# A change to a kernel

A Trainium2 kernel in raw Bass for eight cores. Each change is traced through the code before it is run; then its result is given, and at the end why.

## The inputs

From the reference program:

~~~python
D_MODEL = 1024
BATCH = 8
SEQ = 4096
DEPTH = 1
MIX_WIDTH = D_MODEL
ATT_HEAD_DIM = 64
ATT_HEADS = (MIX_WIDTH // 2) // ATT_HEAD_DIM
ATT_KV_HEADS = max(1, ATT_HEADS // 4)
ATT_GROUP = ATT_HEADS // ATT_KV_HEADS
ATT_SCALE = ATT_HEAD_DIM ** -0.5
WINDOW = 128
BLOCK = WINDOW
N_BUCKETS = 32
MAX_DISTANCE = 128
HG_DK = 128
HG_DV = 128
HG_HEADS = (MIX_WIDTH // 2) // HG_DV
CHUNK = 64
N_EXPERTS = 32
TOP_K = 4
D_FF = D_MODEL
SWIGLU_LIMIT = 7.0
SWIGLU_ALPHA = 1.702
EPS = 1e-5
ATT_Q = ATT_HEADS * ATT_HEAD_DIM
ATT_KV = ATT_KV_HEADS * ATT_HEAD_DIM
HG_K = HG_HEADS * HG_DK
HG_V = HG_HEADS * HG_DV
OUT_IN = ATT_Q + HG_V
IN_SIZES = (ATT_Q, ATT_KV, ATT_KV, HG_K, HG_K, HG_V, HG_V)
IN_COLS = sum(IN_SIZES)
IN_SPLITS = tuple(sum(IN_SIZES[:j + 1]) for j in range(len(IN_SIZES) - 1))
kernel_name = 'hymba_swa_sink_hgrn2_moe_adaln'
def setup_inputs(seed: int = 0) -> dict:
    key = jax.random.key(seed)
    ks = jax.random.split(key, 24)
    f32 = jnp.float32
    L = DEPTH
    def nrm(k, shape, scale):
        return scale * jax.random.normal(k, shape, f32)
    return {
        'x': nrm(ks[0], (BATCH, SEQ, D_MODEL), 1.0),
        'c': nrm(ks[1], (BATCH, D_MODEL), 1.0),
        'w_ada': nrm(ks[2], (L, D_MODEL, 6 * D_MODEL), 0.5 * D_MODEL ** -0.5),
        'b_ada': nrm(ks[3], (L, 6 * D_MODEL), 0.02),
        'g_mix': 1.0 + nrm(ks[4], (L, D_MODEL), 0.02),
        'w_in': nrm(ks[5], (L, D_MODEL, IN_COLS), D_MODEL ** -0.5),
        'b_in': nrm(ks[6], (L, IN_COLS), 0.02),
        'attn_sinks': nrm(ks[7], (L, ATT_HEADS), 0.5),
        'rel_bias': nrm(ks[8], (N_BUCKETS, ATT_HEADS), 0.5),
        'hg_lb': nrm(ks[9], (L + 1, HG_K), 1.0),
        'hg_norm_w': 1.0 + nrm(ks[10], (L, HG_DV), 0.02),
        'w_out': nrm(ks[11], (L, OUT_IN, D_MODEL), OUT_IN ** -0.5),
        'b_out': nrm(ks[12], (L, D_MODEL), 0.02),
        'g_ffn': 1.0 + nrm(ks[13], (L, D_MODEL), 0.02),
        'w_router': nrm(ks[14], (L, D_MODEL, N_EXPERTS), D_MODEL ** -0.5),
        'b_router': nrm(ks[15], (L, N_EXPERTS), 0.01),
        'w_gate_up': nrm(ks[16], (L, N_EXPERTS, D_MODEL, 2 * D_FF), D_MODEL ** -0.5),
        'b_gate_up': nrm(ks[17], (L, N_EXPERTS, 2 * D_FF), 0.02),
        'w_down': nrm(ks[18], (L, N_EXPERTS, D_FF, D_MODEL), D_FF ** -0.5),
        'b_down': nrm(ks[19], (L, N_EXPERTS, D_MODEL), 0.02),
        'g_final': 1.0 + nrm(ks[20], (D_MODEL,), 0.02),
    }
~~~

## The kernel

This version passes the check below. Parts that the changes do not touch are left out, as marked.

~~~python
import contextlib
import math
import numpy as np
import concourse.bass as bass
import concourse.mybir as mybir
from concourse.bass_utils import run_bass_kernel_spmd
F32 = mybir.dt.float32
BF16 = mybir.dt.bfloat16
AF = mybir.ActivationFunctionType
ALU = mybir.AluOpType
AX = mybir.AxisListType
D = 1024
NE = 32
EPS = 1e-5
ATT_SCALE = 64 ** -0.5
IN_COLS = 2816
NEG = -30000.0
PV_C, PV_GMIX, PV_GFFN, PV_BADA, PV_BIN, PV_BQ, PV_LB, PV_NW, PV_SINK, PV_BGU = 0, 8, 16, 24, 72, 94, 98, 106, 107, 111
NPV = PV_BGU + 512
TT = 256
STRIDE = 4096 + TT
NS = TT // 128
MAXT = 4 * 4096 // TT + NE // 2
HHALF = D // 2
I32 = mybir.dt.int32
U32 = mybir.dt.uint32
class _Op:
    __slots__ = ("stream", "fn", "dma", "deps", "sig", "tok", "after", "ns", "lat", "act_set", "n", "path")
OP_NS = {"pe": 230, "act": 620, "dve": 700, "pool": 1270, "sp": 80}
LAT_NS = {"pe": 250, "act": 180, "dve": 120, "pool": 180, "sp": 0}
class Sched:
    STREAMS = ("pe", "act", "dve", "pool", "sp")
    def __init__(self):
        self.ops = {s: [] for s in self.STREAMS}
        self.last_write = {}
        self.readers = {}
        self.dma_counts = {}
        self.last_dma = {}
        self.recorded = []
    def add(self, stream, fn, r=(), w=(), dma=None, ns=None, lat=None, act_set=None):
        op = _Op()
        op.ns = ns if ns is not None else (950 if stream == "pool" and dma else OP_NS[stream])
        op.lat = lat if lat is not None else (4000 if dma else LAT_NS[stream])
        op.act_set, op.n = act_set, len(self.recorded)
        self.recorded.append(op)
        op.stream, op.fn, op.dma, op.sig, op.tok = stream, fn, dma is not None, False, None
        pr = [x for x in r if x.startswith("pb")]
        if pr:
# ... lines 49 to 51 left out
        for x in r:
            d = self.last_write.get(x)
            if d is not None:
                deps[id(d)] = (d, True)
        for x in w:
            d = self.last_write.get(x)
            if d is not None and id(d) not in deps:
                deps[id(d)] = (d, False)
            for rd in self.readers.get(x, ()):
# ... lines 61 to 63 left out
        op.after = [d for d, raw in deps.values()]
# ... lines 65 to 101 left out
        free = {s: 0 for s in self.STREAMS}
# ... lines 103 to 149 left out
    def emit(self, nc, es, tag):
        for s in self.STREAMS:
            c = 0
            for op in self.ops[s]:
                if not op.dma and op.sig:
                    c += 1
                    op.tok = (("eng", s), c)
        keys = [("eng", s) for s in self.STREAMS] + [("dma", k) for k in self.dma_counts]
        sems = {}
        for k in keys:
            sems[k] = es.enter_context(nc.semaphore("%s_%s_%s" % (tag, k[0], k[1])))
        with nc.Block() as block:
            sched = self
            def run_stream(s, eng):
                waited = {}
                for op in sched.ops[s]:
                    need = {}
                    for d in op.deps:
                        k, v = d.tok
                        if k[0] == "dma" and k[1].startswith("T:"):
                            v = sched.dma_counts[k[1]]
                        if need.get(k, 0) < v:
                            need[k] = v
                    for k, v in need.items():
                        if waited.get(k, 0) < v:
                            eng.wait_ge(sems[k], v)
                            waited[k] = v
                    ins = op.fn(eng)
                    if op.dma:
                        ins.then_inc(sems[op.tok[0]], 16)
                    elif op.sig:
                        ins.then_inc(sems[op.tok[0]], 1)
                if s == "sp":
                    for k, c in sched.dma_counts.items():
                        if waited.get(("dma", k), 0) < c:
                            eng.wait_ge(sems[("dma", k)], c)
            @block.tensor
            def _(e):
                run_stream("pe", e)
            @block.scalar
            def _(e):
                run_stream("act", e)
            @block.vector
            def _(e):
                run_stream("dve", e)
            @block.gpsimd
            def _(e):
                run_stream("pool", e)
            @block.sync
            def _(e):
                run_stream("sp", e)
def moe(nc, keep, gt2bc, AB, pv, identb, cnt, w_gu, w_dn, hs, ys):
    with contextlib.ExitStack() as es:
        def sb(name, shape, dt=F32):
            return es.enter_context(nc.sbuf_tensor(name, list(shape), dt))
        def sem(name):
            return keep.enter_context(nc.semaphore("m_" + name))
        NW = 3
        WG = [sb("WG%d" % i, [128, 8, 2 * D], BF16) for i in range(NW)]
        WD = [sb("WD%d" % i, [128, 8, D], BF16) for i in range(NW)]
        hrow = sb("hrow", [128, NS, D], BF16)
        hTm = sb("hTm", [128, 8, TT], BF16)
        aTm = sb("aTm", [128, 8, TT], BF16)
        GB = sb("GB", [128, 2, TT])
        UB = sb("UB", [128, 3, TT])
        SB_ = sb("SB", [128, 2, TT])
        XB = sb("XB", [128, 2, TT])
        Y = sb("Y", [128, NS, D])
        ZT = sb("ZT", [128, HHALF], BF16)
        PG = [es.enter_context(nc.psum_tensor("pg%d" % i, [128, 512], F32)) for i in range(2)]
        PT = [es.enter_context(nc.psum_tensor("pt%d" % i, [128, 4, TT], BF16)) for i in range(2)]
        PD = [es.enter_context(nc.psum_tensor("pd%d" % i, [128, 512], F32)) for i in range(2 * NS)]
        zr, hld, hfree, hTr, tr_, gur, guf, gr, sgr, dv, actr, dr, yr, yst, wf = [
            sem(n) for n in ("zr", "hld", "hfree", "hTr", "tr", "gur", "guf", "gr", "sgr", "dv", "actr", "dr", "yr", "yst", "wf")]
        wl, wd, fl = [[sem("%s%d" % (n, i)) for i in range(NW)] for n in ("wl", "wd", "fl")]
        def take(e, s, n=1):
            e.wait_ge(s, n).then_inc(s, -n)
        def free(e, v):
            h = v.val
            if isinstance(h, bass.RegisterHandles):
                h = h.handles[0]
            e.free_register(h)
        def each_tile(e, regs, ex, body):
            for reg, c in zip(regs, (NE + ex, 2 * NE + ex)):
                e.reg_load(reg, cnt[0:1, c:c + 1])
            with e.If_ne(regs[0], 0):
                with e.Fori(0, regs[0]) as i:
                    body(NS)
                free(e, i)
            e.end_ifs()
            with e.If_ne(regs[1], 0):
                body(1)
            e.end_ifs()
        def counts(e):
            return e.alloc_register("nfull"), e.alloc_register("nhalf")
        with nc.Block() as block:
            @block.sync
            def _(e):
                regs = counts(e)
                n = e.alloc_register("nrows")
                row = e.alloc_register("row")
                frow = e.alloc_register("frow")
                def rows_at(reg, w, act):
                    v = e.snap(reg, min_val=0, max_val=NE * STRIDE - w)
                    for hsj, c0, c1 in hs:
                        act(hsj[bass.DynSlice(v, w), :], c0, c1)
                    vc = e.get_value_cache()
                    free(e, vc.lookup(v * HHALF))
                    free(e, vc.lookup(v * HHALF * 2))
                    free(e, v)
                def fill(ex):
                    e.reg_load(n, cnt[0:1, ex:ex + 1])
                    e.reg_add(frow, n, ex * STRIDE)
                    rows_at(frow, 128, lambda ap, c0, c1: e.dma_start(out=ap, in_=ZT[:, :]).then_inc(fl[ex % NW], 16))
                def load(ns):
                    take(e, hfree)
                    rows_at(row, ns * 128, lambda ap, c0, c1: e.dma_start(
                        out=hrow[:, 0:ns, c0:c1], in_=ap.rearrange("(s p) c -> p s c", p=128)).then_inc(hld, 16))
                    e.reg_add(row, row, ns * 128)
                e.wait_ge(zr, 1)
                for ex in range(NW):
                    fill(ex)
                for ex in range(NE):
                    e.wait_ge(fl[ex % NW], 32 * (ex // NW + 1))
                    e.reg_mov(row, ex * STRIDE)
                    each_tile(e, regs, ex, load)
                    if ex + NW < NE:
                        fill(ex + NW)
                take(e, hfree)
                for hsj, c0, c1 in hs:
                    e.dma_start(out=hrow[:, 0, c0:c1], in_=hsj[0:128, :]).then_inc(hld, 16)
            def transposes(e):
                take(e, hld, 32)
                for sub in range(NS):
                    for kc in range(8):
                        ins = e.transpose(out=PT[kc // 4][:, kc % 4, sub * 128:(sub + 1) * 128], in_=hrow[:, sub, kc * 128:(kc + 1) * 128], identity=identb[:, :])
                ins.then_inc(tr_, 1)
            @block.tensor
            def _(e):
                regs = counts(e)
                e.wait_ge(zr, 1)
                transposes(e)
                for ex in range(NE):
                    W, WDs = WG[ex % NW], WD[ex % NW]
                    def body(ns):
                        w = ns * 128
                        take(e, hTr)
                        for c in range(8):
                            take(e, guf)
                            for gu in range(2):
                                for kc in range(8):
                                    ins = e.matmul(PG[c % 2][:, gu * w:(gu + 1) * w], lhsT=W[:, kc, c * 256 + gu:c * 256 + 256:2], rhs=hTm[:, kc, 0:w],
                                                   start=(kc == 0), stop=(kc == 7))
                            ins.then_inc(gur, 1)
                        transposes(e)
                        for kc in range(8):
                            take(e, actr)
                            for sub in range(ns):
                                for dh in range(2):
                                    ins = e.matmul(PD[sub * 2 + dh][:, :], lhsT=aTm[:, kc, sub * 128:(sub + 1) * 128],
                                                   rhs=WDs[:, kc, dh * 512:(dh + 1) * 512], start=(kc == 0), stop=(kc == 7))
                        ins.then_inc(dr, 1)
                    e.wait_ge(wl[ex % NW], 64 * (ex // NW + 1))
                    e.wait_ge(wd[ex % NW], 32 * (ex // NW + 1))
                    each_tile(e, regs, ex, body)
            def evict_T(e):
                take(e, tr_)
                for kc in range(8):
                    ins = e.activation(out=hTm[:, kc, :], in_=PT[kc // 4][:, kc % 4, :], func=AF.Identity,
                                       scale=AB[:, 16 + kc:17 + kc], bias=AB[:, 24 + kc:25 + kc])
                ins.then_inc(hTr, 1)
                e.sem_inc(hfree, 1)
            @block.scalar
            def _(e):
                regs = counts(e)
                row = e.alloc_register("yrow")
                e.reg_mov(row, 0)
                e.sem_inc(hfree, 1)
                evict_T(e)
                def body(ns):
                    w = ns * 128
                    for c in range(8):
                        take(e, gr)
                        e.activation(out=SB_[:, c % 2, 0:w], in_=GB[:, c % 2, 0:w], func=AF.Sigmoid, scale=1.702).then_inc(sgr, 1)
                    evict_T(e)
                    take(e, yr)
                    v = e.snap(row, min_val=0, max_val=MAXT * TT - w)
                    e.dma_start(out=ys[bass.DynSlice(v, w), :].rearrange("(s p) c -> p s c", p=128), in_=Y[:, 0:ns, :]).then_inc(yst, 16)
                    vc = e.get_value_cache()
                    free(e, vc.lookup(v * D))
                    free(e, vc.lookup(v * D * 4))
                    free(e, v)
                    e.reg_add(row, row, w)
                for ex in range(NE):
                    each_tile(e, regs, ex, body)
                e.wait_ge(yst, 16)
            @block.vector
            def _(e):
                regs = counts(e)
                e.sem_inc(guf, 2)
                e.sem_inc(yst, 16)
                for ex in range(NE):
                    def body(ns):
                        w = ns * 128
                        def mul_sig(c):
                            take(e, sgr)
                            e.tensor_tensor(out=XB[:, c % 2, 0:w], in0=GB[:, c % 2, 0:w], in1=SB_[:, c % 2, 0:w], op=ALU.mult).then_inc(dv, 1)
                        def act_out(c):
                            take(e, dv)
                            e.scalar_tensor_tensor(out=aTm[:, c, 0:w], in0=UB[:, c % 3, 0:w], scalar=8.0, in1=XB[:, c % 2, 0:w],
                                                   op0=ALU.min, op1=ALU.mult).then_inc(actr, 1)
                        for c in range(8):
                            bc = PV_BGU + ex * 16 + c * 2
                            if c >= 2:
                                act_out(c - 2)
                            take(e, gur)
                            e.tensor_scalar(GB[:, c % 2, 0:w], PG[c % 2][:, 0:w], pv[:, bc:bc + 1], 7.0, op0=ALU.add, op1=ALU.min).then_inc(gr, 1)
                            e.tensor_scalar(UB[:, c % 3, 0:w], PG[c % 2][:, w:2 * w], pv[:, bc + 1:bc + 2], -6.0, op0=ALU.add, op1=ALU.max).then_inc(guf, 1)
                            if c >= 1:
                                mul_sig(c - 1)
                        mul_sig(7)
                        act_out(6)
                        act_out(7)
                        take(e, yst, 16)
                        take(e, dr)
                        for sub in range(ns):
                            for dh in range(2):
                                ins = e.tensor_tensor(out=Y[:, sub, dh * 512:(dh + 1) * 512], in0=PD[sub * 2 + dh][:, :],
                                                      in1=gt2bc[:, dh * 512:(dh + 1) * 512], op=ALU.mult)
                        ins.then_inc(yr, 1)
                    each_tile(e, regs, ex, body)
                    e.sem_inc(wf, 1)
            @block.gpsimd
            def _(e):
                def load_w(ex):
                    b = ex % NW
                    for q in range(4):
                        e.dma_start(out=WG[b][:, 2 * q:2 * q + 2, :],
                                    in_=w_gu[ex, q * 256:(q + 1) * 256, :].rearrange("(k p) n -> p k n", p=128)).then_inc(wl[b], 16)
                    for q in range(2):
                        e.dma_start(out=WD[b][:, 4 * q:4 * q + 4, :],
                                    in_=w_dn[ex, q * 512:(q + 1) * 512, :].rearrange("(k p) n -> p k n", p=128)).then_inc(wd[b], 16)
                e.memset(hrow[:, 1, :], 0.0)
                e.memset(ZT[:, :], 0.0).then_inc(zr, 1)
                for ex in range(NE):
                    if ex >= NW:
                        e.wait_ge(wf, ex - NW + 1)
                    load_w(ex)
def final(nc, keep, acc, ys, gfin, W4a, IDa, POSa, adj, iota_e, out, SEQ):
    S = Sched()
    NB = 5
    NG = 5
    NT = SEQ // 128
    with contextlib.ExitStack() as es:
        def sb(name, shape, dt=F32):
            return es.enter_context(nc.sbuf_tensor(name, list(shape), dt))
        XF = sb("XF", [128, NB, D])
        G = sb("G", [128, NG * 4, D])
        OF = sb("OF", [128, 2, D])
        SQ = sb("SQf", [128, D], BF16)
        gfbc = sb("gfbc", [128, D])
        st = sb("st", [128, 3 * NB])
        OH = sb("OHf", [128, 4 * (NT - 1), NE])
        PF = sb("PF", [128, NT, 4])
        PI = sb("PI", [128, NT, 4], I32)
        S.add("sp", lambda e: e.dma_start(out=gfbc[:, :], in_=gfin.partition_broadcast(128)), w=["gf"], dma="gf")
        def rows_of(t0, t1):
            n4 = 4 * (t1 - t0)
            oh = OH[:, 0:n4, :]
            ida, pf, pi, pos = [a[:, t0:t1, :].rearrange("p t k -> p (t k)") for a in (IDa, PF, PI, POSa)]
            pin = ["PI%d" % t for t in range(t0, t1)]
            S.add("dve", lambda e: e.tensor_tensor(out=oh, in0=iota_e.unsqueeze(1).to_broadcast([128, n4, NE]),
                                                   in1=ida.unsqueeze(2).to_broadcast([128, n4, NE]), op=ALU.is_equal), w=["OH"])
            S.add("dve", lambda e: e.tensor_tensor(out=oh, in0=oh, in1=adj[:, :].unsqueeze(1).to_broadcast([128, n4, NE]), op=ALU.mult),
                  r=["OH"], w=["OH"])
            S.add("dve", lambda e: e.tensor_reduce(out=pf, in_=oh, axis=AX.X, op=ALU.add), r=["OH"], w=["PF"])
            S.add("dve", lambda e: e.tensor_tensor(out=pi, in0=pf, in1=pos, op=ALU.add), r=["PF"], w=pin)
        def load(t):
            b = t % NB
            S.add("sp", lambda e: e.dma_start(out=XF[:, b, :], in_=acc[t * 128:(t + 1) * 128, :]), w=["X%d" % b], dma="x%d" % b)
        def gather(t):
            for k in range(4):
                gk = (t % NG) * 4 + k
                S.add("pool", lambda e, k=k, gk=gk: e.indirect_dma_start(out=G[:, gk, :], out_offset=None, in_=ys,
                                                                         in_offset=bass.IndirectOffsetOnAxis(ap=PI[:, t, k:k + 1], axis=0)),
                      r=["PI%d" % t], w=["G%d" % gk], dma="g%d" % gk)
        def combine(t):
            b = t % NB
            ss, rs, rstd = st[:, 3 * b:3 * b + 1], st[:, 3 * b + 1:3 * b + 2], st[:, 3 * b + 2:3 * b + 3]
            for k in range(4):
                gk = (t % NG) * 4 + k
                S.add("dve", lambda e, k=k, gk=gk: e.scalar_tensor_tensor(out=XF[:, b, :], in0=G[:, gk, :], scalar=W4a[:, t, k:k + 1],
                                                                          in1=XF[:, b, :], op0=ALU.mult, op1=ALU.add),
                      r=["G%d" % gk, "X%d" % b], w=["X%d" % b])
            S.add("act", lambda e: e.activation(out=SQ[:, :], in_=XF[:, b, :], func=AF.Square, accum_out=ss), r=["X%d" % b], w=["SQ", "ss%d" % b])
            S.add("act", lambda e: e.activation(out=rs, in_=ss, func=AF.Ln, scale=1.0 / D, bias=EPS), r=["ss%d" % b], w=["rs%d" % b])
            S.add("act", lambda e: e.activation(out=rstd, in_=rs, func=AF.Exp, scale=-0.5), r=["rs%d" % b], w=["rt%d" % b])
        def finish(t):
            b, o = t % NB, t % 2
            rstd = st[:, 3 * b + 2:3 * b + 3]
            S.add("dve", lambda e: e.scalar_tensor_tensor(out=OF[:, o, :], in0=XF[:, b, :], scalar=rstd, in1=gfbc[:, :], op0=ALU.mult, op1=ALU.mult),
                  r=["X%d" % b, "rt%d" % b, "gf"], w=["O%d" % o])
            S.add("act", lambda e: e.dma_start(out=out[t * 128:(t + 1) * 128, :], in_=OF[:, o, :]), r=["O%d" % o], w=["out%d" % t], dma="o%d" % o)
        rows_of(0, 1)
        rows_of(1, NT)
        for t in range(min(NB, NT)):
            load(t)
        for t in range(min(NG, NT)):
            gather(t)
        for t in range(NT):
            combine(t)
            if t + NG < NT:
                gather(t + NG)
            if t >= 1:
                finish(t - 1)
                if t - 1 + NB < NT:
                    load(t - 1 + NB)
        finish(NT - 1)
        S.emit(nc, keep, "f")
def build(SEQ=4096):
    nc = bass.Bass("TRN2", target_bir_lowering=False)
    NGRP = SEQ // 1024
    def din(name, shape):
        return nc.dram_tensor(name, list(shape), F32, kind="ExternalInput").ap()
# ... lines 474 to 482 left out
    cst = din("cst", [128, 640])
    cst2 = din("cst2", [128, 256])
    w_out = din("w_out", [D, D])
    w_router = din("w_router", [D, NE])
    brt = din("brt", [1, NE])
    w_gu = din("w_gu", [NE, D, 2 * D])
    w_dn = din("w_dn", [NE, D, D])
    b_dn = din("b_dn", [NE, D])
    gfin = din("gfin", [1, D])
    out = nc.dram_tensor("out", [SEQ, D], F32, kind="ExternalOutput").ap()
    scr = nc.dram_tensor("scr", [8, 2, 129 * 255], F32, kind="Internal").ap()
    hs = [(nc.dram_tensor("hs%d" % j, [NE * STRIDE, HHALF], BF16, kind="Internal").ap(), j * HHALF, (j + 1) * HHALF) for j in range(2)]
    ys = nc.dram_tensor("ys", [MAXT * TT, D], F32, kind="Internal").ap()
    acc = nc.dram_tensor("acc", [SEQ, D], F32, kind="Internal").ap()
    S = Sched()
    lane_stack = []
    def A(stream, fn, r=(), w=(), dma=None, **kw):
        if lane_stack:
            lane_stack[-1].append((stream, fn, tuple(r), tuple(w), dma, kw))
        else:
            S.add(stream, fn, r=r, w=w, dma=dma, **kw)
    def record(*calls):
        lane_stack.append([])
        for f, *args in calls:
            f(*args)
        return lane_stack.pop()
    def weave(*lanes):
        lanes = [ln for ln in lanes if ln]
        pos = [0] * len(lanes)
        while True:
            live = [i for i in range(len(lanes)) if pos[i] < len(lanes[i])]
            if not live:
                break
            i = min(live, key=lambda j: pos[j] / len(lanes[j]))
            stream, fn, r, w, dm, kw = lanes[i][pos[i]]
            A(stream, fn, r=r, w=w, dma=dm, **kw)
            pos[i] += 1
    with contextlib.ExitStack() as keep, contextlib.ExitStack() as es:
        def sbk(name, shape, dt=F32):
            return keep.enter_context(nc.sbuf_tensor(name, list(shape), dt))
        def sb(name, shape, dt=F32):
            return es.enter_context(nc.sbuf_tensor(name, list(shape), dt))
        def psum(name, shape, dt=F32):
            return es.enter_context(nc.psum_tensor(name, list(shape), dt))
        NTOK = SEQ // 128
        NSL = SEQ // 512
        gt2bc = sbk("gt2bc", [128, D])
        pv = sbk("pv", [128, NPV])
        identb = sbk("identb", [128, 128], BF16)
        cnt = sbk("cnt", [1, 3 * NE], I32)
        W4a = sbk("W4a", [128, NTOK, 4])
        IDa = sbk("IDa", [128, NTOK, 4])
        POSa = sbk("POSa", [128, NTOK, 4])
        cst2t = sbk("cst2t", [128, 256])
        adj = sbk("adj", [128, NE])
        AB = sbk("AB", [128, 32])
        x1 = sb("x1", [128, 2, D])
        x3 = sb("x3", [128, 4, D])
        xn = sb("xn", [128, 2, D], BF16)
        hT = sb("hT", [128, 8, 512], BF16)
        hx = sb("hx", [128, 2, D], BF16)
        RING = 4
        ring = sb("ring", [128, RING, 8, 256], BF16)
        Wd = sb("Wd", [128, 8, D], BF16)
        HG = sb("HG", [128, 12, 512])
        G2 = sb("G2", [128, 9, 512])
        AT = sb("AT", [128, 2, 512])
        den = sb("den", [128, 2, 256])
        PTb = sb("PTb", [128, 4, 512], BF16)
        BS = sb("BS", [128, 7, 512], BF16)
        XSb = sb("XSb", [128, 4, 512], BF16)
        E = sb("E", [128, 2, 8, 128])
# ... lines 555 to 575 left out
        KDT = sb("KDT", [128, 4, 128], BF16)
        state = sb("state", [128, 4, 128])
        ST = sb("ST", [128, 7, 128])
        statebf = sb("statebf", [128, 4, 128], BF16)
        SBF = sb("SBF", [128, 7, 128], BF16)
        comb = sb("comb", [128, 2, NE])
        CT = sb("CT", [32, 128])
# ... lines 583 to 585 left out
        PB = [psum("pb%d" % i, [128, 512]) for i in range(7)]
        PBh = psum("pbh", [128, 1024], BF16)
        N0, N1, S0, AV, G0, G1, R0 = range(7)
        def pbn(i):
            return "pb%d" % i
        lbd, lb, oml, esink = sm[:, 8:12], sm[:, 12:16], sm[:, 16:20], sm[:, 20:24]
        def rings(n):
            c = [0]
            def nxt():
                c[0] += 1
                return (c[0] - 1) % n
            return nxt
# ... lines 598 to 600 left out
        DQ0, E0, EB0, BC0, EK0, OS0 = 0, 2, 4, 6, 7, 8
        def dma(eng, out_, in_, r=(), w=(), key=None, **kw):
            A(eng, lambda e: e.dma_start(out=out_, in_=in_), r=r, w=w, dma=key, **kw)
        def v3(ap, c=4):
            return ap.rearrange("p (c q) -> p c q", c=c)
        def lowp(fn):
            def g(e):
                with nc.allow_low_precision("sum of masked terms with one non-zero, or small integers"):
                    return fn(e)
            return g
        def hg(i):
            return HG[:, i, :]
        def g2(i):
            return G2[:, i, :]
        HGN = ["hg%d" % i for i in range(12)]
# ... lines 616 to 725 left out
        def stats(xt, xres, junk, jres, col, tag):
            c0 = sm[:, col:col + 1]
            A("act", lambda e: e.activation(out=junk, in_=xt, func=AF.Square, accum_out=c0), r=xres, w=jres + ["ss" + tag], ns=1250)
            A("act", lambda e: e.activation(out=c0, in_=c0, func=AF.Ln, scale=1.0 / D, bias=EPS), r=["ss" + tag], w=["ss" + tag], ns=200, act_set="ex")
            A("act", lambda e: e.activation(out=c0, in_=c0, func=AF.Exp, scale=-0.5), r=["ss" + tag], w=["ss" + tag], ns=200, act_set="ex")
            return c0
        def load_w(blk):
            k = w_next()
            dma("pool", ring[:, k, :, :], w_in[:, blk * 256:(blk + 1) * 256].rearrange("(kc p) n -> p kc n", p=128), w=["ring%d" % k], key="ring%d" % k, lat=6000)
            return k
        def fm(k, c0, pb):
            for kc in range(8):
                A("pe", lambda e, kc=kc: e.matmul(PB[pb][:, :], lhsT=ring[:, k, kc, c0:c0 + 128], rhs=hT[:, kc, :], start=(kc == 0), stop=(kc == 7)),
                  r=["ring%d" % k] + ["hT%d" % t for t in range(2)], w=[pbn(pb)])
        def nbank():
            return (N0, N1)[nb_next()]
        def gbank():
            return (G0, G1)[gb_next()]
# ... lines 744 to 815 left out
        def attention(s):
            p = s % 2
            for i in range(4):
# ... lines 819 to 837 left out
                for hf in range(2):
# ... lines 839 to 860 left out
                    A("dve", lambda e, d=d, hf=hf, i=i: e.tensor_tensor(out=aT[:, hf * 2:hf * 2 + 2, i * 128:(i + 1) * 128], in0=v3(PB[AV][:, 0:256], 2),
                                                                       in1=v3(den[:, d, :], 2), op=ALU.mult),
                      r=[pbn(AV), "den%d" % d], w=["aT"], ns=420)
        def halves(ap, BL):
            q = ap.rearrange("p (n j) -> p n j", j=BL)
            return q[:, :, BL // 2:BL], q[:, :, 0:BL // 2]
        def hgrn(s, h):
            p = s % 2
            slot = h
            QF, GS, SG = hg(slot), hg(4 + slot), hg(8 + slot)
# ... lines 871 to 968 left out
        def outproj(s):
            for i in range(4):
                t = s * 4 + i
                dma("sp", x3[:, i, :], x[t * 128:(t + 1) * 128, :], w=["x3_%d" % i], key="xb%d" % i)
                for dh in range(2):
                    pb = nbank()
                    mms = [(aT[:, c, i * 128:(i + 1) * 128], Wd[:, c, dh * 512:(dh + 1) * 512], ["aT", "Wd0"]) for c in range(4)]
                    mms += [(mTh[:, h, i * 128:(i + 1) * 128], Wd[:, 4 + h, dh * 512:(dh + 1) * 512], ["mTh%d" % h, "Wd1"]) for h in range(4)]
                    mms += [(onesb[0:1, :], rows[0:1, dh * 512:(dh + 1) * 512], ["onesb", "rows0"])]
                    for n_, (l_, r_, res) in enumerate(mms):
                        A("pe", lambda e, l_=l_, r_=r_, pb=pb, st_=(n_ == 0), sp_=(n_ == len(mms) - 1): e.matmul(PB[pb][:, :], lhsT=l_, rhs=r_, start=st_, stop=sp_),
                          r=res, w=[pbn(pb)])
                    A("dve", lambda e, pb=pb, dh=dh, i=i: e.tensor_tensor(out=x3[:, i, dh * 512:(dh + 1) * 512], in0=PB[pb][:, :],
                                                                       in1=x3[:, i, dh * 512:(dh + 1) * 512], op=ALU.add),
                      r=[pbn(pb), "x3_%d" % i], w=["x3_%d" % i])
        LG, M8, NM, SMC, EX = rt[:, 0:32], rt[:, 32:40], rt[:, 40:41], rt[:, 41:42], rt[:, 44:48]
        OH, OW, RK = rt[:, 64:192], rt[:, 192:320], rt[:, 320:352]
        I8, POSI = iu[:, 0:8], iu[:, 8:12]
        iota_e, ebase = cst2t[:, 128:160], cst2t[:, 160:192]
        def ke(ap):
            return ap.rearrange("p (k e) -> p k e", k=4)
        def ek(ap):
            return ap.rearrange("p (k e) -> p e k", k=4)
        def overk(ap):
            return ap.unsqueeze(1).to_broadcast([128, 4, NE])
        def overe(ap):
            return ap.unsqueeze(2).to_broadcast([128, 4, NE])
        def router(t):
            i = t % 4
            xt, xr = x3[:, i, :], "x3_%d" % i
            b = t % 2
            hxn = "hx%d" % b
            cb, cbn = comb[:, b, :], "comb%d" % b
            W4, IF4, POS = W4a[:, t, :], IDa[:, t, :], POSa[:, t, :]
            for q in range(2):
# ... lines 1004 to 1007 left out
                A("act", lambda e, q=q: e.copy(out=xT[:, q * 4:(q + 1) * 4, :], in_=v3(PB[R0][:, :])), r=[pbn(R0)], w=["xT%d" % q])
            rstd = stats(xt, [xr], hx[:, b, :], [hxn], 26 + b, "r%d" % b)
            A("act", lambda e: e.activation(out=hx[:, b, :], in_=xt, func=AF.Copy, scale=rstd), r=[xr, "ssr%d" % b], w=[hxn], ns=1150)
            for kc in range(8):
                A("pe", lambda e, kc=kc: e.matmul(PB[R0][:, 0:NE], lhsT=xT[:, kc, :], rhs=wr[:, kc, :], start=(kc == 0), stop=(kc == 7)),
                  r=["xT%d" % (kc // 4), "wr"], w=[pbn(R0)], ns=250)
            A("dve", lambda e: e.scalar_tensor_tensor(out=LG, in0=PB[R0][:, 0:NE], scalar=rstd, in1=brbc[:, :], op0=ALU.mult, op1=ALU.add),
              r=[pbn(R0), "brbc", "ssr%d" % b], w=["LG"], ns=200)
            A("dve", lambda e: e.max(out=M8, in_=LG), r=["LG"], w=["M8"], ns=200)
            A("dve", lambda e: e.max_index(out=I8, in_max=M8, in_values=LG), r=["LG", "M8"], w=["I8"], ns=280)
            A("dve", lambda e: e.tensor_scalar(NM, M8[:, 0:1], -1.0, None, op0=ALU.mult), r=["M8"], w=["NM"], ns=140)
            A("act", lambda e: e.activation(out=EX, in_=M8[:, 0:4], func=AF.Exp, bias=NM), r=["M8", "NM"], w=["EX"], ns=250, act_set="ex")
            A("dve", lambda e: e.tensor_copy(out=IF4, in_=I8[:, 0:4]), r=["I8"], w=["IF4"], ns=170)
            A("dve", lambda e: e.tensor_tensor(out=ke(OH), in0=overk(iota_e), in1=overe(IF4), op=ALU.is_equal), r=["IF4", "cst2"], w=["OH"], ns=290)
            A("dve", lowp(lambda e: e.tensor_reduce(out=selb[:, 0, :], in_=ek(OH), axis=AX.X, op=ALU.add)), r=["OH"], w=["sel"], ns=380)
            A("pe", lambda e: e.matmul(PB[R0][:, 0:NE], lhsT=utri[:, :], rhs=selb[:, 0, :], start=True, stop=False), r=["utri", "sel"], w=[pbn(R0)], ns=100)
            A("pe", lambda e: e.matmul(PB[R0][:, 0:NE], lhsT=onesb[:, :], rhs=selb[:, 1, :], start=False, stop=True), r=["onesb", "selsum"], w=[pbn(R0)], ns=100)
            A("dve", lambda e: e.tensor_tensor(out=RK, in0=PB[R0][:, 0:NE], in1=ebase, op=ALU.add), r=[pbn(R0), "cst2"], w=["RK"], ns=190)
            A("dve", lowp(lambda e: e.tensor_tensor(out=selb[:, 1, :], in0=selb[:, 1, :], in1=selb[:, 0, :], op=ALU.add)), r=["sel", "selsum"], w=["selsum"], ns=170)
            A("dve", lambda e: e.tensor_tensor(out=ke(OW), in0=ke(OH), in1=overk(RK), op=ALU.mult), r=["OH", "RK"], w=["OW"], ns=290)
            A("dve", lambda e: e.tensor_reduce(out=POS, in_=ke(OW), axis=AX.X, op=ALU.add), r=["OW"], w=["POS"], ns=290)
            A("dve", lambda e: e.tensor_copy(out=POSI, in_=POS), r=["POS"], w=["POSI"], ns=250)
            A("dve", lambda e: e.reduce_sum(out=SMC, in_=EX, axis=AX.X), r=["EX"], w=["SMC"], ns=150)
            A("dve", lambda e: e.reciprocal(out=SMC, in_=SMC), r=["SMC"], w=["SMC"], ns=160)
            A("dve", lambda e: e.tensor_scalar(W4, EX, SMC, None, op0=ALU.mult), r=["EX", "SMC"], w=["W4"], ns=230)
            A("dve", lambda e: e.tensor_tensor(out=ke(OW), in0=ke(OH), in1=overe(W4), op=ALU.mult), r=["OH", "W4"], w=["OW"], ns=330)
            A("dve", lambda e: e.tensor_reduce(out=cb, in_=ek(OW), axis=AX.X, op=ALU.add), r=["OW"], w=[cbn], ns=370)
            for k in range(4):
                for hsj, c0, c1 in hs:
                    A("pool", lambda e, k=k, hsj=hsj, c0=c0, c1=c1: e.indirect_dma_start(
                        out=hsj, out_offset=bass.IndirectOffsetOnAxis(ap=POSI[:, k:k + 1], axis=0), in_=hx[:, b, c0:c1], in_offset=None),
                      r=[hxn, "POSI"], w=["hs_%d_%d_%d" % (t, k, c0)], dma="hx%d" % b, ns=1150)
            A("pe", lambda e: e.transpose(out=PB[R0][0:32, 0:128], in_=cb, identity=ident32[:, :]), r=[cbn, "id32"], w=[pbn(R0)], ns=250)
            A("act", lambda e: e.copy(out=CT[:, :], in_=PB[R0][0:32, 0:128]), r=[pbn(R0)], w=["CT"], ns=300)
            for dh in range(2):
                A("pe", lambda e, dh=dh: e.matmul(PB[R0][:, :], lhsT=CT[:, :], rhs=bdn[:, dh * 512:(dh + 1) * 512], start=True, stop=True),
                  r=["CT", "bdn"], w=[pbn(R0)], ns=1000)
                A("dve", lambda e, dh=dh: e.tensor_tensor(out=xt[:, dh * 512:(dh + 1) * 512], in0=PB[R0][:, :], in1=xt[:, dh * 512:(dh + 1) * 512], op=ALU.add),
                  r=[pbn(R0), xr], w=[xr])
            dma("sp", acc[t * 128:(t + 1) * 128, :], xt, r=[xr], w=["acc%d" % t], key="ac%d" % i)
        def routers(s):
            for i in range(4):
                router(s * 4 + i)
        def zeros(s):
            nz = (MAXT - 4 * SEQ // TT) // NSL
            for j in range(4 * SEQ // TT + s * nz, 4 * SEQ // TT + (s + 1) * nz):
                for q in range(NS):
                    dma("sp", ys[j * TT + q * 128:j * TT + (q + 1) * 128, :].rearrange("p (a c) -> p a c", c=128),
                        zt[:, :].unsqueeze(1).to_broadcast([128, 8, 128]), r=["zt"], key="T:zy")
        def heads(s):
            for h in range(4):
                hgrn(s, h)
# ... lines 1060 to 1065 left out
            if s + 1 < NSL:
                lane_i += [(norm_in, s + 1), (qkv, s + 1), (inproj, s + 1, 0)]
            lane_r = [(zeros, s)]
            if s > 0:
                lane_r += [(routers, s - 1)]
            weave(record((heads, s)), record(*lane_i), record(*lane_r))
            outproj(s)
        routers(NSL - 1)
        A("pe", lambda e: e.matmul(PB[R0][:, 0:NE], lhsT=onesb[:, :], rhs=selb[:, 1, :], start=True, stop=True), r=["onesb", "selsum"], w=[pbn(R0)])
        CN, NB, NH, NT, CU = [x1[:, 1, j * NE:(j + 1) * NE] for j in range(5)]
        q3 = x1[:, 0, :].rearrange("p (e j) -> p e j", j=32)
        A("dve", lambda e: e.tensor_copy(out=CN, in_=PB[R0][:, 0:NE]), r=[pbn(R0)], w=["x1_1"])
        A("dve", lambda e: e.tensor_tensor(out=q3, in0=CN.unsqueeze(2).to_broadcast([128, NE, 32]),
                                           in1=cst2t[:, 192:224].unsqueeze(1).to_broadcast([128, NE, 32]), op=ALU.is_gt),
          r=["x1_1", "cst2"], w=["x1_0"])
        A("dve", lambda e: e.tensor_reduce(out=NT, in_=q3, axis=AX.X, op=ALU.add), r=["x1_0"], w=["x1_1"])
        A("dve", lambda e: e.tensor_reduce(out=NB, in_=q3[:, :, 1:32:2], axis=AX.X, op=ALU.add), r=["x1_0"], w=["x1_1"])
        A("dve", lambda e: e.scalar_tensor_tensor(out=NH, in0=NB, scalar=-2.0, in1=NT, op0=ALU.mult, op1=ALU.add), r=["x1_1"], w=["x1_1"])
        A("dve", lambda e: e.tensor_copy(out=cnt[:, :], in_=x1[0:1, 1, 0:3 * NE]), r=["x1_1"], w=["cnt"])
        A("dve", lambda e: e.tensor_tensor_scan(out=CU, data0=onesf[:, 0:NE], data1=NT, initial=0.0, op0=ALU.mult, op1=ALU.add),
          r=["x1_1", "onesf"], w=["x1_1"])
        A("dve", lambda e: e.tensor_tensor(out=CU, in0=CU, in1=NT, op=ALU.subtract), r=["x1_1"], w=["x1_1"])
        A("dve", lambda e: e.scalar_tensor_tensor(out=adj[:, :], in0=CU, scalar=128.0, in1=ebase, op0=ALU.mult, op1=ALU.subtract),
          r=["x1_1", "cst2"], w=["adj"])
        S.order(2600)
        S.emit(nc, keep, "a")
        es.close()
        moe(nc, keep, gt2bc, AB, pv, identb, cnt, w_gu, w_dn, hs, ys)
        final(nc, keep, acc, ys, gfin, W4a, IDa, POSa, adj, iota_e, out, SEQ)
    return nc
def _t5_bucket(dist):
    n = np.maximum(dist, 0)
    nf = np.maximum(n, 1).astype(np.float32)
    large = 16 + (np.log(nf / np.float32(16)) / np.float32(math.log(128 / 16)) * np.float32(16)).astype(np.int32)
    large = np.minimum(large, 31)
    return np.where(n < 16, n, large)
def _static_tables():
    oh = np.zeros((32, 2, 255), np.float32)
    neg = np.zeros((8, 2, 255), np.float32)
    for u in range(255):
        if u <= 127:
            oh[_t5_bucket(np.array(u)), 1, u] = 1.0
            neg[:, 0, u] = NEG
        else:
            oh[_t5_bucket(np.array(u - 127)), 0, u] = 1.0
            neg[:, 1, u] = NEG
    cst = np.zeros((128, 640), np.float32)
    cst[:, 0:128] = np.eye(128, dtype=np.float32)
    s = np.arange(128)[:, None]
    t = np.arange(128)[None, :]
    cst[:, 128:256] = ((s // 8 == t // 8) & (t >= s)).astype(np.float32)
    for li, BL in enumerate((16, 32, 64)):
        cst[:, 256 + li * 128:384 + li * 128] = ((s // BL == t // BL) & (t % BL >= BL // 2) & (s % BL < BL // 2)).astype(np.float32)
    cst2 = np.zeros((128, 256), np.float32)
    cst2[:, 0:128] = (s < t).astype(np.float32)
    cst2[:, 128:160] = np.arange(32, dtype=np.float32)
    cst2[:, 160:192] = np.arange(32, dtype=np.float32) * STRIDE
    cst2[:, 192:224] = 128 * np.arange(32, dtype=np.float32)
    return oh.reshape(32, 510), neg.reshape(8, 510), cst, cst2
def _pack_pvec(b, c, g_mix, b_ada, b_in, g_ffn, hg_lb, hg_norm_w, attn_sinks, b_gate_up):
    pvv = np.zeros((128, NPV), np.float32)
    pvv[:, PV_C:PV_C + 8] = c[b].reshape(8, 128).T
    pvv[:, PV_GMIX:PV_GMIX + 8] = g_mix[0].reshape(8, 128).T
    pvv[:, PV_GFFN:PV_GFFN + 8] = g_ffn[0].reshape(8, 128).T
    pvv[:, PV_BADA:PV_BADA + 48] = b_ada[0].reshape(48, 128).T
    pvv[:, PV_BIN:PV_BIN + 22] = b_in[0].reshape(22, 128).T
    bq = b_in[0][0:512].reshape(8, 64)
    for cc in range(4):
        pvv[0:64, PV_BQ + cc] = bq[cc]
        pvv[64:128, PV_BQ + cc] = bq[4 + cc]
    pvv[:, PV_LB:PV_LB + 8] = hg_lb.reshape(2, 4, 128).transpose(2, 0, 1).reshape(128, 8)
    pvv[:, PV_NW] = hg_norm_w[0]
    pvv[0:64, PV_SINK:PV_SINK + 4] = attn_sinks[0][None, 0:4]
    pvv[64:128, PV_SINK:PV_SINK + 4] = attn_sinks[0][None, 4:8]
    pvv[:, PV_BGU:PV_BGU + 512] = b_gate_up[0].reshape(32, 8, 128, 2).transpose(2, 0, 1, 3).reshape(128, 512)
    return pvv
_NC_CACHE = {}
def run(inputs, SEQ=4096, cores=8):
    f = lambda a: np.ascontiguousarray(np.asarray(a, dtype=np.float32))
    x = f(inputs["x"])
    oh, neg, cst, cst2 = _static_tables()
    b_in = f(inputs["b_in"])
    rowsin = np.zeros((2, D), np.float32)
    rowsin[0] = f(inputs["b_out"])[0]
    rowsin[1, 0:128] = b_in[0][640:768]
    rowsin[1, 128:640] = b_in[0][1792:2304]
    cols = [hd * 64 + np.arange(64) for c in range(4) for hd in (c, 4 + c)] + [np.arange(512, 768), np.arange(1792, 2304)]
    for p in range(2):
        cols += [base + p * 256 + np.arange(256) for base in (768, 2304, 1280)]
    w_in = np.ascontiguousarray(f(inputs["w_in"])[0][:, np.concatenate(cols)])
    shared = dict(
        w_ada=f(inputs["w_ada"])[0], w_in=w_in, bada=f(inputs["b_ada"]), rowsin=rowsin, relb=f(inputs["rel_bias"]), ohb=oh, negb=neg, cst=cst, cst2=cst2,
        w_out=f(inputs["w_out"])[0], w_router=f(inputs["w_router"])[0], brt=f(inputs["b_router"]).reshape(1, NE),
        w_gu=f(inputs["w_gate_up"])[0], w_dn=f(inputs["w_down"])[0], b_dn=f(inputs["b_down"])[0], gfin=f(inputs["g_final"]).reshape(1, D))
    in_maps = []
    for b in range(cores):
        m = dict(shared)
        m["x"] = np.ascontiguousarray(x[b, :SEQ])
        m["pvec"] = _pack_pvec(b, f(inputs["c"]), f(inputs["g_mix"]), f(inputs["b_ada"]), b_in, f(inputs["g_ffn"]), f(inputs["hg_lb"]),
                               f(inputs["hg_norm_w"]), f(inputs["attn_sinks"]), f(inputs["b_gate_up"]))
# ... lines 1166 to 1170 left out
def kernel(**inputs):
    res = run(inputs, SEQ=4096, cores=8)
    return np.stack([np.asarray(r["out"], dtype=np.float32) for r in res.results], axis=0)
~~~

## The check

Each version is built for the chip and then run in the instruction-level simulator with its race detector on. The run must end, and the outputs must be finite and agree with the reference within bounds. A version can fail by a data race, a semaphore race, a deadlock, NaN or inf, wrong values, a read of memory that it has not written, or a refusal by the build. The simulator fills memory that was never written with NaN and refuses most reads of bytes that still belong to an earlier tile. The race detector takes semaphore waits and drains, with what follows from them, as order. Queue order serves between TensorE's matmuls and transposes, except in the row-tile case below; on another engine it does not order a compute instruction's write after an earlier compute instruction's read, whatever the distance. It also counts as data races, when nothing orders them, two engines on one PSUM bank and 32-partition quadrant, reads included; two matmuls from different row tiles of one tiling mode into one bank and quadrant; and two Pool instructions in which different Q7 cores both read or both write the same 16 partitions, the cores being counted from each operand's start partition. A wait on an engine's compute instruction covers its earlier compute instructions. Most reads of SBUF or PSUM bytes last written under another tensor's name are refused, padding included.

## Change 1, to the kernel above

~~~diff
--- before.py
+++ after.py
@@ -18,10 +18,9 @@
 PV_C, PV_GMIX, PV_GFFN, PV_BADA, PV_BIN, PV_BQ, PV_LB, PV_NW, PV_SINK, PV_BGU = 0, 8, 16, 24, 72, 94, 98, 106, 107, 111
 NPV = PV_BGU + 512
 TT = 256
-STRIDE = 4096 + TT
+STRIDE = 4096
 NS = TT // 128
 MAXT = 4 * 4096 // TT + NE // 2
-HHALF = D // 2
 I32 = mybir.dt.int32
 U32 = mybir.dt.uint32
 class _Op:
@@ -198,7 +197,7 @@
             @block.sync
             def _(e):
                 run_stream("sp", e)
-def moe(nc, keep, gt2bc, AB, pv, identb, cnt, w_gu, w_dn, hs, ys):
+def moe(nc, keep, gt2bc, AB, pv, identb, cnt, pad, w_gu, w_dn, hs, ys):
     with contextlib.ExitStack() as es:
         def sb(name, shape, dt=F32):
             return es.enter_context(nc.sbuf_tensor(name, list(shape), dt))
@@ -215,13 +214,13 @@
         SB_ = sb("SB", [128, 2, TT])
         XB = sb("XB", [128, 2, TT])
         Y = sb("Y", [128, NS, D])
-        ZT = sb("ZT", [128, HHALF], BF16)
+        ZT = sb("ZT", [128, D], BF16)
         PG = [es.enter_context(nc.psum_tensor("pg%d" % i, [128, 512], F32)) for i in range(2)]
         PT = [es.enter_context(nc.psum_tensor("pt%d" % i, [128, 4, TT], BF16)) for i in range(2)]
         PD = [es.enter_context(nc.psum_tensor("pd%d" % i, [128, 512], F32)) for i in range(2 * NS)]
         zr, hld, hfree, hTr, tr_, gur, guf, gr, sgr, dv, actr, dr, yr, yst, wf = [
             sem(n) for n in ("zr", "hld", "hfree", "hTr", "tr", "gur", "guf", "gr", "sgr", "dv", "actr", "dr", "yr", "yst", "wf")]
-        wl, wd, fl = [[sem("%s%d" % (n, i)) for i in range(NW)] for n in ("wl", "wd", "fl")]
+        wl, wd, fl = [[sem("%s%d" % (n, i)) for i in range(NW + 1)] for n in ("wl", "wd", "fl")]
         def take(e, s, n=1):
             e.wait_ge(s, n).then_inc(s, -n)
         def free(e, v):
@@ -246,40 +245,26 @@
             @block.sync
             def _(e):
                 regs = counts(e)
-                n = e.alloc_register("nrows")
                 row = e.alloc_register("row")
-                frow = e.alloc_register("frow")
-                def rows_at(reg, w, act):
-                    v = e.snap(reg, min_val=0, max_val=NE * STRIDE - w)
-                    for hsj, c0, c1 in hs:
-                        act(hsj[bass.DynSlice(v, w), :], c0, c1)
+                def load(ns):
+                    w = ns * 128
+                    take(e, hfree)
+                    v = e.snap(row, min_val=0, max_val=NE * STRIDE - w)
+                    e.dma_start(out=hrow[:, 0:ns, :], in_=hs[bass.DynSlice(v, w), :].rearrange("(s p) c -> p s c", p=128)).then_inc(hld, 16)
                     vc = e.get_value_cache()
-                    free(e, vc.lookup(v * HHALF))
-                    free(e, vc.lookup(v * HHALF * 2))
+                    free(e, vc.lookup(v * D))
+                    free(e, vc.lookup(v * D * 2))
                     free(e, v)
-                def fill(ex):
-                    e.reg_load(n, cnt[0:1, ex:ex + 1])
-                    e.reg_add(frow, n, ex * STRIDE)
-                    rows_at(frow, 128, lambda ap, c0, c1: e.dma_start(out=ap, in_=ZT[:, :]).then_inc(fl[ex % NW], 16))
-                def load(ns):
-                    take(e, hfree)
-                    rows_at(row, ns * 128, lambda ap, c0, c1: e.dma_start(
-                        out=hrow[:, 0:ns, c0:c1], in_=ap.rearrange("(s p) c -> p s c", p=128)).then_inc(hld, 16))
-                    e.reg_add(row, row, ns * 128)
+                    e.reg_add(row, row, w)
                 e.wait_ge(zr, 1)
-                for ex in range(NW):
-                    fill(ex)
                 for ex in range(NE):
-                    e.wait_ge(fl[ex % NW], 32 * (ex // NW + 1))
+                    e.wait_ge(fl[ex % (NW + 1)], 16 * (ex // (NW + 1) + 1))
                     e.reg_mov(row, ex * STRIDE)
                     each_tile(e, regs, ex, load)
-                    if ex + NW < NE:
-                        fill(ex + NW)
                 take(e, hfree)
-                for hsj, c0, c1 in hs:
-                    e.dma_start(out=hrow[:, 0, c0:c1], in_=hsj[0:128, :]).then_inc(hld, 16)
+                e.dma_start(out=hrow[:, 0, :], in_=hs[0:128, :]).then_inc(hld, 16)
             def transposes(e):
-                take(e, hld, 32)
+                take(e, hld, 16)
                 for sub in range(NS):
                     for kc in range(8):
                         ins = e.transpose(out=PT[kc // 4][:, kc % 4, sub * 128:(sub + 1) * 128], in_=hrow[:, sub, kc * 128:(kc + 1) * 128], identity=identb[:, :])
@@ -391,10 +376,17 @@
                                     in_=w_dn[ex, q * 512:(q + 1) * 512, :].rearrange("(k p) n -> p k n", p=128)).then_inc(wd[b], 16)
                 e.memset(hrow[:, 1, :], 0.0)
                 e.memset(ZT[:, :], 0.0).then_inc(zr, 1)
+                def fill(ex):
+                    e.indirect_dma_start(out=hs, out_offset=bass.IndirectOffsetOnAxis(ap=pad[:, ex:ex + 1], axis=0),
+                                         in_=ZT[:, :], in_offset=None).then_inc(fl[ex % (NW + 1)], 16)
+                e.wait_ge(zr, 1)
+                fill(0)
                 for ex in range(NE):
                     if ex >= NW:
                         e.wait_ge(wf, ex - NW + 1)
                     load_w(ex)
+                    if ex + 1 < NE:
+                        fill(ex + 1)
 def final(nc, keep, acc, ys, gfin, W4a, IDa, POSa, adj, iota_e, out, SEQ):
     S = Sched()
     NB = 5
@@ -491,7 +483,7 @@
     gfin = din("gfin", [1, D])
     out = nc.dram_tensor("out", [SEQ, D], F32, kind="ExternalOutput").ap()
     scr = nc.dram_tensor("scr", [8, 2, 129 * 255], F32, kind="Internal").ap()
-    hs = [(nc.dram_tensor("hs%d" % j, [NE * STRIDE, HHALF], BF16, kind="Internal").ap(), j * HHALF, (j + 1) * HHALF) for j in range(2)]
+    hs = nc.dram_tensor("hs", [NE * STRIDE, D], BF16, kind="Internal").ap()
     ys = nc.dram_tensor("ys", [MAXT * TT, D], F32, kind="Internal").ap()
     acc = nc.dram_tensor("acc", [SEQ, D], F32, kind="Internal").ap()
     S = Sched()
@@ -536,6 +528,7 @@
         cst2t = sbk("cst2t", [128, 256])
         adj = sbk("adj", [128, NE])
         AB = sbk("AB", [128, 32])
+        pad = sbk("pad", [128, NE], I32)
         x1 = sb("x1", [128, 2, D])
         x3 = sb("x3", [128, 4, D])
         xn = sb("xn", [128, 2, D], BF16)
@@ -1033,10 +1026,9 @@
             A("dve", lambda e: e.tensor_tensor(out=ke(OW), in0=ke(OH), in1=overe(W4), op=ALU.mult), r=["OH", "W4"], w=["OW"], ns=330)
             A("dve", lambda e: e.tensor_reduce(out=cb, in_=ek(OW), axis=AX.X, op=ALU.add), r=["OW"], w=[cbn], ns=370)
             for k in range(4):
-                for hsj, c0, c1 in hs:
-                    A("pool", lambda e, k=k, hsj=hsj, c0=c0, c1=c1: e.indirect_dma_start(
-                        out=hsj, out_offset=bass.IndirectOffsetOnAxis(ap=POSI[:, k:k + 1], axis=0), in_=hx[:, b, c0:c1], in_offset=None),
-                      r=[hxn, "POSI"], w=["hs_%d_%d_%d" % (t, k, c0)], dma="hx%d" % b, ns=1150)
+                A("pool", lambda e, k=k: e.indirect_dma_start(
+                    out=hs, out_offset=bass.IndirectOffsetOnAxis(ap=POSI[:, k:k + 1], axis=0), in_=hx[:, b, :], in_offset=None),
+                  r=[hxn, "POSI"], w=["hs_%d_%d" % (t, k)], dma="hx%d" % b, ns=1150)
             A("pe", lambda e: e.transpose(out=PB[R0][0:32, 0:128], in_=cb, identity=ident32[:, :]), r=[cbn, "id32"], w=[pbn(R0)], ns=250)
             A("act", lambda e: e.copy(out=CT[:, :], in_=PB[R0][0:32, 0:128]), r=[pbn(R0)], w=["CT"], ns=300)
             for dh in range(2):
@@ -1072,7 +1064,8 @@
             outproj(s)
         routers(NSL - 1)
         A("pe", lambda e: e.matmul(PB[R0][:, 0:NE], lhsT=onesb[:, :], rhs=selb[:, 1, :], start=True, stop=True), r=["onesb", "selsum"], w=[pbn(R0)])
-        CN, NB, NH, NT, CU = [x1[:, 1, j * NE:(j + 1) * NE] for j in range(5)]
+        CN, NB, NH, NT, CU, P0, P1 = [x1[:, 1, j * NE:(j + 1) * NE] for j in range(7)]
+        prow, spare = cst2t[:, 224:225], x1[:, 1, 7 * NE:7 * NE + 1]
         q3 = x1[:, 0, :].rearrange("p (e j) -> p e j", j=32)
         A("dve", lambda e: e.tensor_copy(out=CN, in_=PB[R0][:, 0:NE]), r=[pbn(R0)], w=["x1_1"])
         A("dve", lambda e: e.tensor_tensor(out=q3, in0=CN.unsqueeze(2).to_broadcast([128, NE, 32]),
@@ -1087,10 +1080,19 @@
         A("dve", lambda e: e.tensor_tensor(out=CU, in0=CU, in1=NT, op=ALU.subtract), r=["x1_1"], w=["x1_1"])
         A("dve", lambda e: e.scalar_tensor_tensor(out=adj[:, :], in0=CU, scalar=128.0, in1=ebase, op0=ALU.mult, op1=ALU.subtract),
           r=["x1_1", "cst2"], w=["adj"])
+        A("dve", lambda e: e.tensor_scalar(P1, CN, 4096.0, 4096.0, op0=ALU.is_lt, op1=ALU.mult), r=["x1_1"], w=["x1_1"])
+        A("dve", lambda e: e.scalar_tensor_tensor(out=P1, in0=P1, scalar=-1.0, in1=ebase, op0=ALU.add, op1=ALU.add), r=["x1_1", "cst2"], w=["x1_1"])
+        A("dve", lambda e: e.tensor_reduce(out=spare, in_=P1, axis=AX.X, op=ALU.max), r=["x1_1"], w=["x1_1"])
+        A("dve", lambda e: e.tensor_scalar(P0, CN, prow, None, op0=ALU.add), r=["x1_1", "cst2"], w=["x1_1"])
+        A("dve", lambda e: e.tensor_scalar(P1, P0, 4096.0, None, op0=ALU.is_lt), r=["x1_1"], w=["x1_1"])
+        A("dve", lambda e: e.tensor_tensor(out=P0, in0=P0, in1=ebase, op=ALU.add), r=["x1_1", "cst2"], w=["x1_1"])
+        A("dve", lambda e: e.tensor_scalar(P0, P0, spare, None, op0=ALU.subtract), r=["x1_1"], w=["x1_1"])
+        A("dve", lambda e: e.tensor_tensor(out=P0, in0=P0, in1=P1, op=ALU.mult), r=["x1_1"], w=["x1_1"])
+        A("dve", lambda e: e.tensor_scalar(pad[:, :], P0, spare, None, op0=ALU.add), r=["x1_1"], w=["pad"])
         S.order(2600)
         S.emit(nc, keep, "a")
         es.close()
-        moe(nc, keep, gt2bc, AB, pv, identb, cnt, w_gu, w_dn, hs, ys)
+        moe(nc, keep, gt2bc, AB, pv, identb, cnt, pad, w_gu, w_dn, hs, ys)
         final(nc, keep, acc, ys, gfin, W4a, IDa, POSa, adj, iota_e, out, SEQ)
     return nc
 def _t5_bucket(dist):
@@ -1120,6 +1122,7 @@
     cst2[:, 0:128] = (s < t).astype(np.float32)
     cst2[:, 128:160] = np.arange(32, dtype=np.float32)
     cst2[:, 160:192] = np.arange(32, dtype=np.float32) * STRIDE
+    cst2[:, 224] = np.arange(128, dtype=np.float32)
     cst2[:, 192:224] = 128 * np.arange(32, dtype=np.float32)
     return oh.reshape(32, 510), neg.reshape(8, 510), cst, cst2
 def _pack_pvec(b, c, g_mix, b_ada, b_in, g_ffn, hg_lb, hg_norm_w, attn_sinks, b_gate_up):
~~~

### Trace

1. Hunks in order.
 - Constants: `STRIDE` goes from 4352 to 4096 and `HHALF` is dropped.
 - `moe` gains `pad`; `ZT` grows from 512 to 1024 bf16 columns.
 - `wl, wd, fl` have four semaphores each instead of three.
 - Sync queue: `fill` and `rows_at` go, `load` issues one DMA over `hs`, and the `fl` wait uses modulus 4 and 16 per fill.
 - `transposes` takes 16 from `hld`, not 32.
 - Pool queue: `fill` becomes an indirect scatter of `ZT` at `pad[:, ex]`, after `wait_ge(zr, 1)`.
 - `hs` becomes one DRAM tensor [131072, 1024]; `pad` [128, 32] int32 joins the kept SBUF tensors.
 - The router scatters whole 1024-column rows, four DMAs per tile instead of eight.
 - The tail adds `P0`, `P1`, `prow`, `spare` and nine Vector instructions writing `pad`; `cst2[:, 224]` holds 0..127.

2. Space in `moe`. Per partition: `WG` 98304, `WD` 49152, `hrow`/`hTm`/`aTm` 12288, `GB`/`UB`/`SB_`/`XB` 9216, `Y` 8192, `ZT` 2048, sum 179200. Kept: 4096+2492+256+384+1536+1024+128+128+128 = 10172. The total, 189372, is well under the roughly 208 KiB usable. The first phase grows by 128 bytes only; its total cannot be formed because declarations are left out.

3. DRAM size. `hs` is 131072 × 1024 × 2 = 268435456 bytes, exactly 2^28. Unsplit at the old stride it would have been 285212672. Byte offsets stay under 2^31 and fp32 row indices under 2^24. The Trainium skill does not say that such a tensor is refused.

4. Does the smaller stride let experts overlap? A token position is `e*4096 + rank`, rank at most 4095, so tokens stay inside their region. The old overflow came from 128 padding rows after a count near 4096. The new chain handles that: `P0 = CN + p`, `P1 = P0 < 4096`, then `(P0 + ebase - spare) * P1 + spare`. For ex=0 with CN=500, p=0 gives row 500 and p=127 gives 627. For ex=1 with CN=4050, p=45 gives 4095+4096 and p=46 gives `spare`. No write crosses into a neighbour's tokens.

5. Is `spare` harmless? For CN<4096 the candidate is `4096 - 1 + ebase`, the last row of that region; for CN=4096 it is `ebase - 1`, below. The maximum is the last row of the highest non-full expert, which holds no token. For ordinary counts it is 131071. Repeated indices within one DMA leave one writer's data, by the Trainium skill's DMA page, and all writers carry zeros. With counts around 512 no index is redirected at all.

6. Is every row that `load` reads written? Tiles cover ceil(CN/128)*128 rows. CN=500 reads 0..511 and padding covers 500..627; CN=512 reads exactly the token rows. The closing `hs[0:128, :]` read lies inside tokens plus 128 zero rows of expert 0. The 256-row branch runs `NT//2` times, so a half tile reads only 128 rows. These bytes are written.

7. The new Vector operands. `prow` is column 224 of `cst2t`, outside 192:224 and inside 256. The load of `cst2t` is in left-out lines, so whether it spans the tensor cannot be read; the readers name "cst2". `P0` is x1 columns 160–191, `P1` 192–223, `spare` 224; `cnt` copies columns 0–95 only. Each added instruction reads and writes "x1_1", so the chain has a recorded dependency at every link, including `spare` as a [128,1] fp32 scalar. `P1` is rewritten only after the reduce read it, because the reduce writes "x1_1" too. The final write converts fp32 to int32, the same kind of conversion `POSI` makes.

8. Who orders `pad` against the Pool scatter? Its writer is in the scheduler's Block and its reader in `moe`'s Block. `cnt` crosses the same boundary, written by Vector and read with `reg_load` on other engines, and `hrow` reuses released SBUF; the crossing depends on the end of the Block. `pad` is kept past `es.close()`, so its name and bytes do not change.

9. Fill data: `ZT` is set by a memset that increments `zr`. Pool waits `zr >= 1` before `fill(0)`. `zr` is never decremented, so Sync and PE still meet it. Removing the Sync fills drops no wait, since Sync retains its `zr` and `fl` waits.

10. `fl` arithmetic. Expert 0 waits `fl[0] >= 16`, expert 4 `fl[0] >= 32`, expert 31 `fl[3] >= 128`; fills 3, 7, ..., 31 supply 8×16 = 128. Could fill 4 satisfy the wait for fill 0? It is issued in trip ex=3 after `wf >= 1`. Vector increments `wf` after expert 0's tiles, which need `dr`, PE's `hld`, and hence Sync's load after `fl[0] >= 16`. In trip 15, fill 16 follows `wf >= 13`, so expert 12 has finished. Ring size four matches that lead. With an empty expert the link would vanish, but 16384 assignments over 32 experts of near-unit random logits make that remote.

11. Deadlock. PE transposes the next tile before its down matmuls, so expert k's last tile needs `fill(k+1)`. That is issued in trip k after `wf >= k-2`, meaning experts through k-3 are done. For k=31 the closing load needs no new fill. A run of three consecutive empty experts could close a cycle: `fill(k+4)` would need expert k done. Inputs of this size give no such run.

12. Does the scatter for ex+1 race with loads of ex? For ex=0 the load covers at most rows 0–4095, while fill 1 writes 4096+CN onward. Later loads wait for their own fill. The four router scatters of a tile are already mutually unordered onto one tensor at data-dependent rows, so addresses rather than the whole tensor appear to be compared.

13. `hld`: one DMA now adds 16 per load, the closing load included, and each `transposes` takes 16. `hfree` still admits one load at a time, after the previous transposes. `hx` counts fall from 128 to 64 per tile, and the scheduler derives them from recorded DMAs. `wl[3]` and `wd[3]` stay unused. In `load`, freed values `v * D` and `v * D * 2` match row length and bf16 size, paralleling `v * D * 4` for fp32 `ys`.

14. Weighing. The riskiest new access is the Pool scatter into `hs` beside Sync's loads; `e.wait_ge(fl[ex % (NW + 1)], 16 * (ex // (NW + 1) + 1))` and disjoint expert regions close it. Residual risks are empty experts and the hidden `cst2t` load. The forecast is a pass.

Verdict before the run: it passes the check (chance of passing: 82 in 100).

### Result

The version passed the check. It also gave the right result on a Trainium2 chip.

## Why change 1 passed

A near version failed with a semaphore race:

~~~text
SemaphoreRace: Pool (I-36836) increments semaphore 167:m_fl0 from 16 to 32 and is not ordered after SP (I-15805)'s wait for it >= 16, which can be met by Pool (I-36812) (incremented it to 16) and also by this update: on hardware the wait may pass after either.
~~~

From that version to this one:

~~~diff
--- before.py
+++ after.py
@@ -221,5 +221,5 @@
         zr, hld, hfree, hTr, tr_, gur, guf, gr, sgr, dv, actr, dr, yr, yst, wf = [
             sem(n) for n in ("zr", "hld", "hfree", "hTr", "tr", "gur", "guf", "gr", "sgr", "dv", "actr", "dr", "yr", "yst", "wf")]
-        wl, wd, fl = [[sem("%s%d" % (n, i)) for i in range(NW)] for n in ("wl", "wd", "fl")]
+        wl, wd, fl = [[sem("%s%d" % (n, i)) for i in range(NW + 1)] for n in ("wl", "wd", "fl")]
         def take(e, s, n=1):
             e.wait_ge(s, n).then_inc(s, -n)
@@ -259,5 +259,5 @@
                 e.wait_ge(zr, 1)
                 for ex in range(NE):
-                    e.wait_ge(fl[ex % NW], 16 * (ex // NW + 1))
+                    e.wait_ge(fl[ex % (NW + 1)], 16 * (ex // (NW + 1) + 1))
                     e.reg_mov(row, ex * STRIDE)
                     each_tile(e, regs, ex, load)
@@ -379,5 +379,5 @@
                 def fill(ex):
                     e.indirect_dma_start(out=hs, out_offset=bass.IndirectOffsetOnAxis(ap=pad[:, ex:ex + 1], axis=0),
-                                         in_=ZT[:, :], in_offset=None).then_inc(fl[ex % NW], 16)
+                                         in_=ZT[:, :], in_offset=None).then_inc(fl[ex % (NW + 1)], 16)
                 e.wait_ge(zr, 1)
                 fill(0)
~~~

The delicate place is reuse of an `fl` semaphore by a later fill. `fill(ex + 1)` is issued in trip `ex`, and the only wait on another engine ahead of it is `e.wait_ge(wf, ex - NW + 1)`, applied from trip 3 onward. So when fill m goes out, experts only through m-4 are known finished.

With `fl[ex % NW]`, fill 3 shares `fl[0]` with fill 0 and is issued in trip 2, where Pool has no `wf` wait. Nothing places it after Sync's wait of 16 for expert 0, or after fill 0's increment. The message names `m_fl0` going from 16 to 32; each fill adds 16, so the update to 32 is fill 3, the one to 16 is fill 0, and the SP wait for 16 is expert 0's.

With `NW + 1`, the next user of `fl[0]` is fill 4, in trip 3 after `wf >= 1`. Given a tile for expert 0, that count follows Vector's `take(e, dr)`, hence PE, the load, and Sync's wait. The count 16 can then come from fill 0 alone.

The deciding rule is in the message: a wait must not be satisfiable by a second increment that is ordered neither after the wait nor after the increments it counted. The Trainium skill's DMA page agrees: two in-flight DMAs sharing a semaphore can mix partial counts, so 16 need not mean either landed. The near version on a chip: not run. The passing version ran correctly on one.

The trace in hindsight. The forecast was right. Step 10 decided it: fill 4 follows `wf >= 1`, and "Ring size four matches that lead" is the property the near version lacked.

Step 5, "The maximum is the last row of the highest non-full expert", is false if experts 30 and 31 are both full: expert 31's candidate is 31*4096-1 = 126975, expert 30's last token row, above expert 29's 122879. Counts near 512 never reach it.

Step 7, "Each added instruction reads and writes "x1_1"", is false: the ninth writes only "pad".

Step 10, "With an empty expert the link would vanish", is too broad: it vanishes only if no earlier expert has a tile. Otherwise PE runs `transposes` for the next tile before the earlier expert's last `dr`, and that tile's load follows Sync's `fl` waits for the empty experts between.

The result settles the unseen `cst2t` load and the address comparison of step 12 for this input. The empty-expert cycle of step 11 stays possible and was not run.

To carry over. When DMA fills move to another queue with a different lead, check that the number of semaphores in their ring exceeds how far that queue can run ahead of the waiter, or that each later fill on a semaphore is ordered after the earlier fill's increment; here `wf` gives a lead that needs four, not three.
